# A change to a kernel

A Trainium2 kernel in Tile. Each change is traced through the code before it is run; then its result is given, and at the end why.

## The inputs

From the reference program:

~~~python
D_MODEL = 1024
BATCH = 1
SEQ = 512
DEPTH = 2
HEAD_DIM = 64
N_SLOTS = 8
DILATED_GROUPS = ((128, 1), (512, 4), (2048, 16))
N_GROUPS = len(DILATED_GROUPS)
HALF_SPAN = 64
BLK = 64
ATT_WIDTH = N_SLOTS * HEAD_DIM
QKV_WIDTH = N_GROUPS * 3 * ATT_WIDTH
ALIBI_MAX = 8.0
POOL_WINDOWS = (2, 4, 8, 16)
POOL_GROUP = 128
POOL_WIDTH = len(POOL_WINDOWS) * POOL_GROUP
IN_WIDTH = QKV_WIDTH + POOL_WIDTH + 2 * D_MODEL
D_FF = -(-8 * D_MODEL // (3 * 256)) * 256
ALPHA = (2 * DEPTH) ** 0.25
BETA = (8 * DEPTH) ** -0.25
LN_EPS = 1e-5
N_MOD = 6
kernel_name = "hybrid_dilated_attn_pool_deepnorm_adaln"
_drawn_inputs = setup_inputs
def setup_inputs(seed: int = 0) -> dict:
    key = jax.random.key(seed)
    ks = jax.random.split(key, 20)
    f32 = jnp.float32
    nrm = lambda k, shape, s: jax.random.normal(k, shape, f32) * s
    L = DEPTH
    return {
        "x": nrm(ks[0], (BATCH, SEQ, D_MODEL), 1.0),
        "c": nrm(ks[1], (BATCH, D_MODEL), 1.0),
        "w_ada": nrm(ks[2], (L, D_MODEL, N_MOD * D_MODEL), 0.2 * D_MODEL ** -0.5),
        "b_ada": nrm(ks[3], (L, N_MOD * D_MODEL), 0.01),
        "w_in": nrm(ks[4], (L, D_MODEL, IN_WIDTH), D_MODEL ** -0.5),
        "w_pool_mix": nrm(ks[5], (L, len(POOL_WINDOWS), POOL_GROUP, POOL_GROUP), POOL_GROUP ** -0.5),
        "pool_scale": 1.0 + nrm(ks[6], (L, POOL_WIDTH), 0.1),
        "w_att_out": nrm(ks[7], (L, ATT_WIDTH, D_MODEL), ATT_WIDTH ** -0.5),
        "w_pool_out": nrm(ks[8], (L, POOL_WIDTH, D_MODEL), POOL_WIDTH ** -0.5),
        "w_o": nrm(ks[9], (L, D_MODEL, D_MODEL), BETA * D_MODEL ** -0.5),
        "ln1_g": 1.0 + nrm(ks[10], (L, D_MODEL), 0.05),
        "ln1_b": nrm(ks[11], (L, D_MODEL), 0.02),
        "w_ffn_in": nrm(ks[12], (L, D_MODEL, 2 * D_FF), D_MODEL ** -0.5),
        "w_ffn_out": nrm(ks[13], (L, D_FF, D_MODEL), BETA * D_FF ** -0.5),
        "ln2_g": 1.0 + nrm(ks[14], (L, D_MODEL), 0.05),
        "ln2_b": nrm(ks[15], (L, D_MODEL), 0.02),
    }
def setup_inputs(seed=0):
    import zlib
    import numpy as np
    out = dict(_drawn_inputs(seed))
    spreads = {}
    factors = {'b_ada': 6.908}
    for name, (base, spread) in spreads.items():
        noise = np.random.default_rng([zlib.crc32(name.encode()), seed]).standard_normal(out[name].shape)
        drawn = base * np.exp(spread * noise) if base else spread * noise
        out[name] = __import__('jax').numpy.asarray(drawn.astype(out[name].dtype))
    for name, factor in factors.items():
        out[name] = (out[name] * factor).astype(out[name].dtype)
    return out
~~~

## The kernel

This version passes the check below.

~~~python
import math
from contextlib import ExitStack
import numpy as np
import concourse.bacc as bacc
import concourse.bass as bass
import concourse.tile as tile
from concourse import mybir
from concourse._compat import with_exitstack
from concourse.bass_utils import run_bass_kernel_spmd
F32 = mybir.dt.float32
F32R = mybir.dt.float32r
AF = mybir.ActivationFunctionType
ALU = mybir.AluOpType
D = 1024
S = 512
L = 2
HD = 64
NH = 8
NG = 3
RATES = (1, 4, 16)
SPAN = 64
ATT = NH * HD
WINDOWS = (2, 4, 8, 16)
DFF = 2816
P = 128
KD = D // P
KF = DFF // P
NT = S // P
ALPHA = (2 * L) ** 0.25
EPS = 1e-5
NEG = -1e30
NRES = 5
TAIL_MIX = "g0x8 g1 c0 g1x2 c0x4 g1x5 g2 c1 g2 c1x2 c0 c1 g2 c0 c1 g2x5 c0x2 c1 c2 c1 g3 c0 g3 c1 c2 g3 c2 hx2 g3 h c2 c1 c2 g3 c1 g3x2 h g3 c3x3 h nx2 c2 c3 h c2 c3 c2x2 nx5 c2 nx2 c3 n c3x3 nx2 c3"
TAIL_FFN = "g0 h g1 g0x3 h g0 c0 g2 c0 h c0 g1 h g1x3 g2 c0 c1 g2 c1 g3x2 c1 g2 c0 g2 c1 c0 hx2 c2 h g3 c0x2 g3x2 c0x2 h c2x2 nx2 c1x2 c2x2 nx2 c2 c1 c3 c1x2 c3x2 c1 c3 n c3 c2x3 n c2 nx3 c3 n c3x4 nx6"
TAIL_END = "g0x5 c0x2 g1x5 c0x2 c1x2 g2x5 c1x2 c2x2 e3 c2x2 c3x4"
NBR = 3
NW = 8
def slope(g, h):
    return 2.0 ** (-8.0 * (8 * g + h + 1) / 24.0)
class Net:
    def __init__(self, ctx, tc, a):
        self.tc = tc
        self.nc = tc.nc
        self.a = a
        pool = lambda name, bufs, **k: ctx.enter_context(tc.tile_pool(name=name, bufs=bufs, **k))
        self.cst = pool("cst", 1)
        self.sb = pool("sb", 1)
        self.ps = pool("ps", 1, space=bass.MemoryType.PSUM)
        self.dr = pool("dr", 1, space=bass.MemoryType.DRAM)
        self.n = 0
        self.plan = self.chunks()
        self.raws, self.ready = {}, {}
        self.pos = 0
        self.attn, self.ada, self.later = [], [], []
        self.gate = [[] for _ in range(2 * L)]
        self.scaled = set()
    def chunks(self):
        a, out = self.a, []
        res = lambda k: "w" if k < 4 else "g"
        for l in range(L):
            out += [(a["w_in"][l, k], res(k) if l == 0 else res(7 - k), -1) for k in range(KD)]
            out += [(a["w_in"][l, k], "w") for k in range(8, 12)]
            out += [(a["w_in"][l, k], "w") for k in range(36, 40)]
            out += [(a["w_in"][l, k], "w") for k in range(12, 36)]
            for m in range(8):
                if m % 2 == 0:
                    out.append((a["w_pool_out"][l, m // 2], "w"))
                out.append((a["w_in"][l, 48 + m], "w"))
            for m in range(8):
                if m % 2 == 0:
                    out.append((a["w_att_out"][l, m // 2], "w"))
                out.append((a["w_in"][l, 40 + m], "w"))
            out += [(a["w_o"][l, k], "w" if 3 <= k < 7 else "g", 2 * l) for k in range(KD)]
            out += [(a["w_ffn_in"][l, m], "w" if m < 4 or m >= 2 * NBR else "g", -1 if m < 2 * NBR else None) for m in range(2 * KF)]
            out += [(a["w_ffn_out"][l, k], res(k - KF + NRES) if k >= KF - NRES else "w", 2 * l + 1) for k in range(KF)]
        return out
    def prefetch(self, loads, splits, scales=None):
        n = len(self.plan)
        scales = max(splits, scales or splits)
        loads = max(loads, scales)
        info = lambda i: (self.plan[i] + (None,))[2]
        for i in range(min(n, self.pos + loads)):
            if i not in self.raws and i not in self.ready:
                self.raws[i] = self.chunk(self.plan[i][0])
        for i in range(min(n, self.pos + scales)):
            if i in self.raws and i not in self.scaled and info(i) is not None and info(i) >= 0:
                assert not self.ada
                self.scaled.add(i)
                self.nc.gpsimd.tensor_mul(self.raws[i], self.raws[i], self.gate[info(i)][0])
        for i in range(min(n, self.pos + splits)):
            if i not in self.ready:
                raw = self.raws.pop(i)
                if self.plan[i][1] == "w":
                    hi, lo = (self.t("w", [P, D], F32R, NW) for _ in range(2))
                else:
                    hi, lo = self.g([P, D], F32R), self.g([P, D], F32R)
                self.split(hi, lo, raw, info(i) == -1)
                self.ready[i] = (hi, lo)
    def weights(self, loads=7, splits=3):
        self.prefetch(max(loads, 1), max(splits, 1), loads - 1)
        w = self.ready[self.pos]
        self.ready[self.pos] = True
        self.pos += 1
        return w
    def defer(self, n, fn):
        self.later.append([n, fn])
    def slot(self):
        due, keep = [], []
        for e in self.later:
            e[0] -= 1
            (due if e[0] <= 0 else keep).append(e)
        self.later = keep
        for e in due:
            e[1]()
        self.attn = [g for g in self.attn if next(g, True) is None]
        while self.ada:
            if next(self.ada[0], True) is None:
                break
            self.ada.pop(0)
    def drain(self):
        while self.later or self.attn or self.ada:
            self.slot()
    def name(self, s):
        self.n += 1
        return f"{s}_{self.n}"
    def t(self, tag, shape, dt, bufs):
        return self.sb.tile(shape, dt, tag=tag, name=self.name(tag), bufs=bufs)
    def g(self, shape=(P, 2, S), dt=F32):
        return self.t("g", list(shape), dt, 24)
    def bank(self, tag="mm"):
        return self.ps.tile([P, S], F32, tag=tag, name=self.name(tag), bufs={"mm": 4, "s": 2, "pt": 2}[tag])
    def consts(self):
        nc, a = self.nc, self.a
        self.ident = self.cst.tile([P, P], F32, name="ident")
        self.eps = self.cst.tile([P, 1], F32, name="eps")
        self.silc = self.cst.tile([P, D], F32, name="silc")
        self.tab = self.cst.tile([P, 4, 256], F32, name="tab")
        self.qsc = self.cst.tile([P, 8], F32, name="qsc")
        self.edge = self.cst.tile([P, 4, 2, 8], F32, name="edge")
        self.bcol = self.cst.tile([P, L, 48], F32, name="bcol")
        self.pcol = self.cst.tile([P, L, 4], F32, name="pcol")
        self.mod = self.cst.tile([P, L, 48], F32, name="modc")
        one = self.cst.tile([P, P], F32, name="one")
        row = self.g([1, D])
        nc.vector.memset(self.eps, EPS)
        nc.vector.memset(one, 1.0)
        nc.scalar.dma_start(out=row, in_=a["c"])
        nc.gpsimd.dma_start(out=self.ident, in_=a["k_ident"])
        nc.gpsimd.dma_start(out=self.bcol, in_=a["b_col"])
        b1 = self.bcol[:, :, 0:32].rearrange("p l (k e) -> p l k e", e=2)[:, :, :, 1]
        for b in (b1, self.bcol[:, :, 32:48]):
            nc.gpsimd.tensor_scalar(b, b, 1.0, None, op0=ALU.add)
        nc.scalar.activation(row, row, AF.Silu)
        nc.scalar.activation(self.t("nm", [P, 1], F32, 4), self.eps, AF.Sqrt)
        self.one = one
        self.sbank = [self.bank() for _ in range(2)]
        for hf in range(2):
            nc.tensor.matmul(self.sbank[hf], lhsT=one[0:1], rhs=row[:, hf * S : hf * S + S], start=True, stop=True)
    def warm(self, n):
        for _ in range(n):
            self.nc.tensor.matmul(self.bank()[:, 0:P], lhsT=self.one, rhs=self.one, start=True, stop=True)
    def more_consts(self):
        nc, a = self.nc, self.a
        nc.gpsimd.dma_start(out=self.qsc, in_=a["k_qsc"])
        nc.gpsimd.dma_start(out=self.tab, in_=a["k_tab"])
        nc.gpsimd.dma_start(out=self.edge, in_=a["k_edge"])
        nc.gpsimd.dma_start(out=self.pcol, in_=a["p_col"])
    def chunk(self, src):
        raw = self.t("raw", [P, D], F32, 6)
        self.nc.sync.dma_start(out=raw, in_=src)
        return raw
    def split(self, dst_hi, dst_lo, src, pool=False):
        self.nc.scalar.copy(dst_hi, src)
        (self.nc.gpsimd if pool else self.nc.vector).tensor_sub(dst_lo, src, dst_hi.bitcast(F32))
    def ada_load(self, l, m):
        return self.chunk(self.a["w_ada"][l, m])
    def ada_part(self, l, m, raw):
        self.nc.vector.scalar_tensor_tensor(raw, raw, 1.0, self.silc, op0=ALU.mult, op1=ALU.mult, accum_out=self.mod[:, l, m : m + 1])
    def ada_bias(self, l, m, n):
        c = slice(m, m + n)
        self.nc.vector.tensor_add(self.mod[:, l, c], self.mod[:, l, c], self.bcol[:, l, c])
    def ada_run(self, lc, mc, lg, mg, out):
        nc = self.nc
        cols = [(lc, mc + i) for i in range(16)] if lc < L else []
        jobs = cols + [(lg, mg + i) for i in range(KD)]
        raws = {}
        for i in range(len(jobs) + 1):
            if i < len(jobs):
                raws[i] = self.ada_load(*jobs[i])
            if i >= 1:
                self.ada_part(*jobs[i - 1], raws.pop(i - 1))
            if i and i == len(cols):
                self.ada_bias(lc, mc, 16)
            yield
        self.ada_bias(lg, mg, KD)
        yield
        yield
        pt = self.bank("pt")
        nc.tensor.transpose(pt[0:KD, 0:P], self.mod[:, lg, mg : mg + KD], self.ident)
        gr = self.t("gr", [KD, P], F32, 1)
        nc.vector.tensor_copy(gr, pt[0:KD, 0:P])
        d = self.dr.tile([1, D], F32, tag="dg", name=self.name("dg"), bufs=2)
        nc.gpsimd.dma_start(out=d.rearrange("o (k p) -> (o k) p", k=KD), in_=gr)
        row = self.g([P, D])
        nc.gpsimd.dma_start(out=row, in_=d.broadcast_to([P, D]))
        out.append(row)
    def mm3(self, out, whi, wlo, xhi, xlo, first, last):
        mm = self.nc.tensor.matmul
        mm(out, lhsT=whi, rhs=xhi, start=first, stop=False)
        mm(out, lhsT=whi, rhs=xlo, start=False, stop=False)
        mm(out, lhsT=wlo, rhs=xhi, start=False, stop=last)
    def proj(self, out, w, x, ks, woff=0, cols=slice(None), ends=None):
        hi, lo = w
        a, b = ends or (ks[0], ks[-1])
        for k in ks:
            o = woff + k * P
            xk = x(k)
            self.mm3(out[:, cols], hi[:, o : o + P], lo[:, o : o + P], xk[:, 0, cols], xk[:, 1, cols], k == a, k == b)
    def rstd(self, ss, n=1, scale=1.0 / D):
        nc = self.nc
        r = self.t("rs", [P, n], F32, 4)
        ve = self.t("ve", [P, n], F32, 4)
        tmp = self.t("nt", [P, n], F32, 4)
        nc.scalar.activation(r, ss, AF.Sqrt, bias=self.eps, scale=scale)
        nc.vector.tensor_scalar(ve, ss, -0.5 * scale, -0.5 * EPS, op0=ALU.mult, op1=ALU.add)
        nc.vector.reciprocal(r, r)
        if n == 1:
            nc.vector.scalar_tensor_tensor(tmp, r, ve, r, op0=ALU.mult, op1=ALU.mult)
        else:
            nc.vector.tensor_mul(tmp, r, ve)
            nc.vector.tensor_mul(tmp, tmp, r)
        nc.vector.scalar_tensor_tensor(r, tmp, 1.5, r, op0=ALU.add, op1=ALU.mult)
        return r
    def new_h(self):
        self.hA = [self.t("h", [P, 4, 2, S], F32R, 2) for _ in range(2)]
    def h(self, k):
        return self.hA[k // 4][:, k % 4]
    def h_turn(self, hn):
        nc = self.nc
        pbs = []
        for b in range(2):
            pb = self.bank("s")
            for i in range(4):
                k = 4 * b + i
                nc.tensor.transpose(pb[:, i * P : i * P + P], hn[:, k * P : k * P + P], self.ident)
            pbs.append(pb)
        return pbs
    def first_h(self):
        nc = self.nc
        xin = self.a["x"].rearrange("(r i) d -> r i d", r=NT)
        xs = [self.g([P, D]) for _ in range(NT)]
        for t in range(NT):
            nc.sync.dma_start(out=xs[t], in_=xin[t])
        hnT = [self.g([P, 2, S]) for _ in range(4)]
        hs = [self.g([P, D]) for _ in range(NT)]
        self.araw = {}
        self.first_ada(0, 0)
        self.prefetch(1, 0)
        self.first_ada(1, 0)
        mv = self.t("mv4", [P, NT, 2], F32, 1)
        nm = self.t("nm4", [P, NT], F32, 1)
        rs = {}
        def stat(t):
            st = self.t("bst", [P, 2, 6], F32, 2)
            for i in range(2):
                nc.vector.bn_stats(out=st[:, i, :], in_=xs[t][:, i * S : i * S + S])
            nc.vector.bn_aggr(out=mv[:, t], in_=st)
        def stat_act(t):
            ns = self.t("nm", [P, 1], F32, 4)
            nc.scalar.activation(hs[t], xs[t], AF.Identity, scale=1.0 / D, accum_out=mv[:, t, 0:1])
            nc.scalar.activation(ns, mv[:, t, 0:1], AF.Copy, scale=-(D ** -0.5))
            nc.scalar.activation(hs[t], xs[t], AF.Square, bias=ns, scale=D ** -0.5, accum_out=mv[:, t, 1:2])
        def root(t):
            nc.vector.tensor_scalar(nm[:, t : t + 2], mv[:, t : t + 2, 0], -1.0, None, op0=ALU.mult)
            rs[t // 2] = self.rstd(mv[:, t : t + 2, 1], 2, 1.0)
        def norm(t, eng):
            r = rs[t // 2][:, t % 2 : t % 2 + 1]
            eng.tensor_scalar(hs[t], xs[t], nm[:, t : t + 1], r, op0=ALU.add, op1=ALU.mult)
        late = []
        def turn(t, rest=()):
            for b in range(2):
                pb = self.bank("pt" if b else "s")
                for i in range(4):
                    k = 4 * b + i
                    nc.tensor.transpose(pb[:, i * P : i * P + P], hs[t][:, k * P : k * P + P], self.ident)
                for i in range(2):
                    o = hnT[2 * b + i][:, :, t * P : t * P + P]
                    s = pb[:, i * 2 * P : (i + 1) * 2 * P].rearrange("p (a n) -> p a n", a=2)
                    if (b, i) in rest:
                        late.append((o, s))
                    else:
                        nc.scalar.copy(o, s)
        def silc(hf):
            nc.scalar.copy(self.silc[:, hf * S : hf * S + S], self.sbank[hf])
        stat(0)
        stat(1)
        root(0)
        norm(0, nc.gpsimd)
        norm(1, nc.gpsimd)
        stat_act(2)
        silc(0)
        stat(3)
        root(2)
        silc(1)
        norm(2, nc.vector)
        norm(3, nc.gpsimd)
        turn(0)
        turn(1)
        self.ada_part(0, 0, self.araw[0][0])
        self.ada_part(0, 1, self.araw[0][1])
        self.ada_bias(0, 0, 2)
        turn(2)
        turn(3, ((0, 1), (1, 0), (1, 1)))
        self.warm(9)
        self.prefetch(1, 1)
        return hnT, late
    def first_ada(self, k, stage):
        if stage == 0:
            self.araw[k] = [self.ada_load(0, 2 * k + c) for c in range(2)]
        else:
            for c in range(2):
                self.ada_part(0, 2 * k + c, self.araw[k][c])
            self.ada_bias(0, 2 * k, 2)
    def first_h_tile(self, hnT, k, late=()):
        nc = self.nc
        hh = self.h(k)
        src = hnT[k // 2][:, k % 2, :]
        nc.vector.tensor_scalar(src, src, self.mod[:, 0, 2 * k + 1 : 2 * k + 2], self.mod[:, 0, 2 * k : 2 * k + 1], op0=ALU.mult, op1=ALU.add)
        nc.scalar.copy(hh[:, 0, :], src)
        for o, i in late:
            nc.vector.tensor_copy(o, i)
        nc.vector.tensor_sub(hh[:, 1, :], src, hh[:, 0, :].bitcast(F32))
    def values(self, l, hnT, late=()):
        nc = self.nc
        self.vb = [self.g([P, 2, S]) for _ in range(NT)]
        w, pv = {}, {}
        def part(k, p, g, steps=(0, 1, 2)):
            hh, tk, c = self.h(k), slice(p * P, p * P + P), slice(g * S, g * S + S)
            for i in steps:
                hi, wi = ((0, 0), (1, 0), (0, 1))[i]
                nc.tensor.matmul(pv[p, g], lhsT=hh[:, hi, tk], rhs=w[k][wi][:, c], start=k == 0 and i == 0, stop=k == KD - 1 and i == 2)
        def done(p, g):
            if (p + g) % 2:
                nc.vector.tensor_copy(self.vb[p][:, g, :], pv[p, g])
            else:
                nc.scalar.copy(self.vb[p][:, g, :], pv[p, g])
        if hnT is not None:
            first = [(p, g) for g in range(2) for p in range(NT)][:7]
            for (p, g), tag in zip(first, ["mm"] * 4 + ["s"] * 2 + ["pt"]):
                pv[p, g] = self.bank(tag)
            self.first_h_tile(hnT, 0, late)
            self.first_ada(1, 1)
            for k in range(KD):
                w[k] = self.weights(2, 2 if k + 1 < KD else 1)
                if k + 2 < KD:
                    self.first_ada(k + 2, 0)
                for i in range(3):
                    for p, g in first:
                        part(k, p, g, (i,))
                    if i == 0 and k + 1 < KD:
                        self.first_h_tile(hnT, k + 1)
                if k + 2 < KD:
                    self.first_ada(k + 2, 1)
            for p, g in first:
                done(p, g)
            rest = [(3, 1)]
        else:
            rest = [(p, g) for p in range(NT) for g in range(2)]
        for p, g in rest:
            pv[p, g] = self.bank("pt" if p in (0, 3) else "mm")
            for k in range(KD):
                if k not in w:
                    w[k] = self.weights(4, 1)
                part(k, p, g)
                if hnT is None and k % 4 == 3:
                    yield
            if (p, g) == (3, 1):
                self.prefetch(4, 2)
            done(p, g)
        self.vs = [self.g([P, 2, S]) for _ in range(3)]
        def shifted(j, vp):
            for b, tag in enumerate(("s", "pt")):
                sh = range(4) if b == 0 else range(4, 5)
                pt = self.bank(tag)
                for i, s in enumerate(sh):
                    nc.tensor.transpose(pt[:, i * P : i * P + P], vp[:, s].rearrange("d u c -> d (u c)"), self.ident)
                for i, s in enumerate(sh):
                    o = self.vs[s // 2][:, s % 2, j * P : j * P + P]
                    if i % 2:
                        nc.scalar.copy(o, pt[:, i * P : i * P + P])
                    else:
                        nc.vector.tensor_copy(o, pt[:, i * P : i * P + P])
        for j in range(4):
            self.slot()
            pb = self.bank()
            self.proj(pb, self.weights(), self.h, range(KD))
            self.defer(2, lambda j=j, vp=self.padded(pb): shifted(j, vp))
    def padded(self, pb):
        nc = self.nc
        vp = self.t("kp", [P, 5, 8, 16], F32, 5)
        src = pb.rearrange("d (c u t) -> d t u c", c=16, u=8)
        nc.gpsimd.memset(vp[:, 0, 0:4], 0.0)
        nc.gpsimd.memset(vp[:, 4, 4:8], 0.0)
        nc.scalar.copy(vp[:, 0:4, 4:8], src[:, :, 0:4])
        nc.vector.tensor_copy(vp[:, 1:5, 0:4], src[:, :, 4:8])
        return vp
    def stacked(self, full, his, los):
        nc = self.nc
        sides = (slice(0, 64), slice(64, 128))
        for h, hs in enumerate(sides):
            nc.scalar.copy(his[h][hs], full[hs])
        for h, hs in enumerate(sides):
            nc.vector.tensor_sub(los[h], full[hs], his[h][hs].bitcast(F32))
    def key_tiles(self, pb):
        full = self.padded(pb)
        ks = [self.t("kp", [P, 5, 8, 16], F32R, 5) for _ in range(4)]
        self.stacked(full, ks, (ks[2][0:64], ks[3][64:128]))
        for k in (ks[0], ks[2]):
            self.nc.gpsimd.tensor_copy(k[64:128], k[0:64].bitcast(F32))
        for k in (ks[1], ks[3]):
            self.nc.gpsimd.tensor_copy(k[0:64], k[64:128].bitcast(F32))
        return ks
    def query_tiles(self, pb, j):
        full = self.t("q0", [P, S], F32, 2)
        o = full.rearrange("d (t c) -> d t c", t=4)
        self.nc.scalar.activation(o, pb.rearrange("d (c t) -> d t c", t=4), AF.Copy, scale=self.qsc[:, j : j + 1])
        q = self.g([P, 2, S], F32R)
        self.stacked(full, (q[:, 0], q[:, 1]), (q[64:128, 0], q[0:64, 1]))
        return q
    def pair_queries(self, pb, sc):
        q = self.g([P, 2, S], F32R)
        self.nc.scalar.activation(q[:, 0], pb, AF.Copy, scale=sc)
        self.nc.vector.scalar_tensor_tensor(q[:, 1], pb, sc, q[:, 0].bitcast(F32), op0=ALU.mult, op1=ALU.subtract)
        return q
    def pair_keys(self, pb):
        nc = self.nc
        ks = [self.g([P, NT, 2, P], F32R) for _ in range(2)]
        src = pb.rearrange("d (t k) -> d t k", t=NT)
        sides = (slice(0, 64), slice(64, 128))
        for k in ks:
            for h, hs in enumerate(sides):
                nc.gpsimd.memset(k[hs, :, 1 - h].bitcast(F32), 0.0)
        for h, hs in enumerate(sides):
            nc.scalar.copy(ks[0][hs, :, h], src[hs])
        for h, hs in enumerate(sides):
            nc.vector.tensor_sub(ks[1][hs, :, h], src[hs], ks[0][hs, :, h].bitcast(F32))
        return ks
    def qk(self, l, j):
        out = {}
        for nm in ("q0", "k0", "q1", "k1", "q2", "k2"):
            self.slot()
            pb = self.bank()
            self.proj(pb, self.weights(), self.h, range(KD))
            if nm == "k0":
                out[nm] = self.key_tiles(pb)
            elif nm == "q0":
                out[nm] = self.query_tiles(pb, j)
            elif nm[0] == "q":
                out[nm] = self.pair_queries(pb, self.qsc[:, 4 + j : 5 + j])
            else:
                out[nm] = self.pair_keys(pb)
        return out
    def attention(self, j, x, res):
        nc = self.nc
        st = self.t("st", [P, 2, 4, 2, 2], F32, 2)
        sta = self.t("sta", [P, 4, 2, 2], F32, 2)
        pr, ptr, pvs = {}, {}, {}
        def scores(blk):
            s, tt = divmod(blk, 2)
            pr[blk] = self.g([P, 2, 2, 256])
            sc = [self.bank("s") for _ in range(2)]
            for ti in range(2):
                t = 2 * tt + ti
                tk = slice(t * P, t * P + P)
                mm = nc.tensor.matmul
                for h in range(2):
                    if s == 0:
                        o = sc[h][:, ti * 256 : ti * 256 + 256]
                        q, ks = x["q0"][:, h, tk], x["k0"]
                        k = lambda z: z[:, t : t + 2].rearrange("d b u c -> d (b u c)")
                        mm(o, lhsT=q, rhs=k(ks[h]), start=True, stop=False)
                        mm(o, lhsT=q, rhs=k(ks[2 + h]), start=False, stop=True)
                    else:
                        o = sc[ti][:, h * 256 : h * 256 + 256]
                        q, ks = x[f"q{h + 1}"], x[f"k{h + 1}"]
                        k = lambda z: z[:, t].rearrange("d h k -> d (h k)")
                        self.mm3(o, q[:, 0, tk], q[:, 1, tk], k(ks[0]), k(ks[1]), True, True)
            for ti in range(2):
                t = 2 * tt + ti
                for h in range(2):
                    o = pr[blk][:, h, ti]
                    if s == 0:
                        tb, acc = (0 if t == 0 else 2 if t == 3 else 1), sta[:, t, h]
                        i0, i1, o2 = sc[h][:, ti * 256 : ti * 256 + 256], self.tab[:, tb], o
                    else:
                        acc = st[:, 1, t, h]
                        i0 = sc[ti].rearrange("q (g h k) -> q h g k", g=2, h=2)[:, h]
                        i1, o2 = (z.rearrange("q (g k) -> q g k", g=2) for z in (self.tab[:, 3], o))
                    nc.vector.tensor_tensor_reduce(
                        out=o2, in0=i0, in1=i1, op0=ALU.add, op1=ALU.min,
                        scale=-slope(s, 2 * j + h), scalar=3e38, accum_out=acc[:, 0:1],
                    )
                    nc.scalar.activation(o, o, AF.Exp, bias=acc[:, 0:1], scale=-1.0, accum_out=acc[:, 1:2])
        def transposes(blk):
            ptr[blk] = self.g([P, 2, S])
            if blk < 2:
                for h in range(2):
                    pt = self.bank("pt")
                    for ti in range(2):
                        for b in range(2):
                            c = (2 * ti + b) * P
                            nc.tensor.transpose(pt[:, c : c + P], pr[blk][:, h, ti, b * P : b * P + P], self.ident)
                    if h:
                        nc.vector.tensor_copy(ptr[blk][:, h], pt)
                    else:
                        nc.scalar.copy(ptr[blk][:, h], pt)
            else:
                pt = self.bank("pt")
                for h in range(2):
                    for ti in range(2):
                        c = (2 * h + ti) * P
                        nc.tensor.transpose(pt[:, c : c + P], pr[blk][:, h, ti, 0:P], self.ident)
                o = ptr[blk].rearrange("k h (t b q) -> k (h t) b q", t=2, b=2)
                i = pr[blk].rearrange("q h t (b k) -> q (h t) b k", b=2)
                nc.vector.transpose(o[:, :, 1], i[:, :, 1])
                nc.scalar.copy(o[:, :, 0], pt.rearrange("k (a q) -> k a q", a=4))
        def values(blk):
            s, tt = divmod(blk, 2)
            if tt == 0:
                pvs[s] = self.bank()
            pv = pvs[s]
            for ti in range(2):
                t = 2 * tt + ti
                for b in range(2):
                    for h in range(2):
                        hd = (2 * j + h) * HD
                        c = (2 * ti + b) * P
                        rhs = ptr[blk][:, h, c : c + P]
                        if s == 0:
                            o = pv[64 * h : 64 * h + 64].rearrange("d (c t) -> d t c", t=4)[:, t]
                            v = self.vs[(t + b) // 2][:, (t + b) % 2, hd : hd + HD]
                        else:
                            o = pv[64 * h : 64 * h + 64, t * P : t * P + P]
                            v = self.vb[t][:, b, hd : hd + HD]
                        nc.tensor.matmul(o, lhsT=v, rhs=rhs, start=b == 0, stop=b == 1)
        def exchange():
            d1 = self.dr.tile([P, 16], F32, tag="d1", name=self.name("d1"), bufs=2)
            nc.gpsimd.dma_start(out=d1, in_=sta.rearrange("q t h e -> q (t h e)"))
            nc.gpsimd.dma_start(out=st[:, 0].rearrange("q p h e -> q p (h e)"), in_=d1.rearrange("(p c) (t e) -> (c t) p e", p=4, t=4))
        wt = self.t("wt", [P, 2, 2, 4], F32, 2)
        def weigh():
            nmn = self.t("nmn", [P, 4, 2], F32, 2)
            es = self.t("es", [P, 2, 2, 4], F32, 2)
            z = self.t("z1", [P, 2, 4], F32, 2)
            nc.vector.tensor_tensor(nmn, st[:, 0, :, :, 0], st[:, 1, :, :, 0], op=ALU.min)
            for s in range(2):
                nc.vector.tensor_sub(wt[:, s], nmn.rearrange("q p h -> q h p"), st[:, s, :, :, 0].rearrange("q p h -> q h p"))
            nc.scalar.activation(wt, wt, AF.Exp)
            for s in range(2):
                nc.vector.tensor_mul(es[:, s], wt[:, s], st[:, s, :, :, 1].rearrange("q p h -> q h p"))
            nc.vector.tensor_add(z, es[:, 0], es[:, 1])
            nc.vector.reciprocal(z, z)
            for s in range(2):
                nc.vector.tensor_mul(wt[:, s], wt[:, s], z)
        def spread():
            pt = self.bank("pt")
            nc.tensor.transpose(pt[0:16, 0:P], wt.rearrange("q s h p -> q (s h p)"), self.ident)
            wr = self.t("wr", [16, P], F32, 2)
            nc.vector.tensor_copy(wr, pt[0:16, 0:P])
            d2 = self.dr.tile([2, 2, S], F32, tag="d2", name=self.name("d2"), bufs=2)
            nc.gpsimd.dma_start(out=d2.rearrange("s h (p i) -> (s h p) i", p=4), in_=wr)
            wb = self.g([P, 2, S])
            for h in range(2):
                nc.gpsimd.dma_start(out=wb[64 * h : 64 * h + 64], in_=d2[:, h][None].broadcast_to([64, 2, S]))
            return wb
        def combine(wb):
            for s in range(2):
                nc.vector.tensor_mul(wb[:, s], pvs[s], wb[:, s])
            nc.vector.tensor_add(wb[:, 0], wb[:, 0], wb[:, 1])
            at = self.g([P, 2, S], F32R)
            self.split(at[:, 0], at[:, 1], wb[:, 0])
            res.append(at)
        for i in range(4):
            if i >= 1:
                transposes(i - 1)
            scores(i)
            if i == 2:
                exchange()
            if i == 3:
                values(0)
                values(1)
            yield
        transposes(3)
        weigh()
        yield
        values(2)
        values(3)
        wb = spread()
        yield
        yield
        combine(wb)
    def pooling(self, l, res):
        nc = self.nc
        mix = self.t("q0", [P, 4, P], F32, 2)
        nc.gpsimd.dma_start(out=mix, in_=self.a["w_mix"][l])
        mw = self.g([P, 2, 4, P], F32R)
        self.split(mw[:, 0], mw[:, 1], mix)
        def mixed(g, pp):
            pm = self.bank()
            self.mm3(pm, mw[:, 0, g], mw[:, 1, g], pp[:, 0], pp[:, 1], True, True)
            po = self.g([P, 2, S], F32R)
            sc = self.pcol[:, l, g : g + 1]
            nc.scalar.activation(po[:, 0], pm, AF.Copy, scale=sc)
            nc.vector.scalar_tensor_tensor(po[:, 1], pm, sc, po[:, 0].bitcast(F32), op0=ALU.mult, op1=ALU.subtract)
            res.append(po)
        for g, win in enumerate(WINDOWS):
            self.slot()
            pb = self.bank()
            self.proj(pb, self.weights(), self.h, range(KD))
            E = S + 16
            u = self.g([P, D])
            nc.gpsimd.memset(u[:, 0:8], 0.0)
            nc.gpsimd.memset(u[:, 8 + S : E], 0.0)
            nat = lambda z, p: z.rearrange("c (t u s p) -> c p s t u", t=4, u=8, s=4)[:, p]
            cls = lambda z, p: z.rearrange("c (p s u t) -> c p s t u", p=4, s=4, u=8)[:, p]
            for p in range(4):
                nc.scalar.copy(nat(u[:, 8 : 8 + S], p), cls(pb, p))
            cur = self.g([P, D])
            nc.vector.tensor_add(cur[:, 1:E], u[:, 0 : E - 1], u[:, 1:E])
            lo, hi, sft = 1, E, 1
            for i in range(g):
                nb = self.g([P, D])
                lo, hi = lo + sft, hi - sft
                nc.vector.tensor_add(nb[:, lo:hi], cur[:, lo - sft : hi - sft], cur[:, lo + sft : hi + sft])
                cur = nb
                sft *= 2
            for i in range(2):
                o = cur[:, 8:16] if i == 0 else cur[:, S : S + 8]
                nc.vector.tensor_mul(o, o, self.edge[:, g, i])
            v = u[:, 8 : 8 + S]
            nc.vector.scalar_tensor_tensor(v, cur[:, 8 : 8 + S], 1.0 / win, v, op0=ALU.mult, op1=ALU.subtract)
            pp = self.g([P, 2, S], F32R)
            def parts(cur=cur, v=v, pp=pp, nat=nat, cls=cls):
                for p in range(4):
                    nc.scalar.copy(cls(cur[:, 0:S], p), nat(v, p))
                self.split(pp[:, 0], pp[:, 1], cur[:, 0:S])
            self.defer(1, parts)
            self.defer(3, lambda g=g, pp=pp: mixed(g, pp))
    def gates(self, l, pooled):
        nc = self.nc
        ty = []
        for m in range(8):
            self.slot()
            if m % 2 == 0:
                wp = self.weights()
                tm = self.g([P, 2, S])
                ty += [tm[:, 0], tm[:, 1]]
            pg = self.bank()
            self.proj(pg, self.weights(), self.h, range(KD))
            nc.scalar.activation(ty[m], pg, AF.Sigmoid)
            py = self.bank()
            self.proj(py, wp, lambda k: pooled[k], range(4), woff=(m % 2) * S)
            nc.vector.tensor_mul(ty[m], ty[m], py)
        return ty
    def merge(self, l, att, ty):
        nc = self.nc
        out = []
        for m in range(8):
            self.slot()
            if m % 2 == 0:
                wa = self.weights()
                sg = self.g([P, 2, S])
            pg = self.bank()
            self.proj(pg, self.weights(), self.h, range(KD))
            s = sg[:, m % 2]
            nc.scalar.activation(s, pg, AF.Sigmoid)
            if m == 7:
                self.prefetch(7, 6)
            py = self.bank()
            self.proj(py, wa, lambda k: att[k], range(4), woff=(m % 2) * S)
            nc.vector.tensor_mul(s, s, py)
            nc.vector.tensor_add(s, s, ty[m])
            mg = self.g([P, 2, S], F32R)
            self.split(mg[:, 0], mg[:, 1], s)
            out.append(mg)
        self.drain()
        return out
    def tail(self, src, nres, rows, xsrc, xdst, nxt, script, calls):
        nc = self.nc
        K = len(src)
        tags = ("s", "s", "pt", "pt", "mm", "mm", "mm", "mm")
        acc = [[self.bank(tags[2 * t + hf]) for hf in range(2)] for t in range(NT)]
        def gemm(t, k, w, hfs=(0, 1)):
            hi, lo = w
            tk = slice(t * P, t * P + P)
            mm = nc.tensor.matmul
            for part, ws in ((0, (hi, lo)), (1, (hi,))):
                for wi, wx in enumerate(ws):
                    for hf in hfs:
                        mm(acc[t][hf], lhsT=src[k][:, part, tk], rhs=wx[:, hf * S : hf * S + S],
                               start=k == 0 and part == 0 and wi == 0, stop=k == K - 1 and part == 1)
        for k in range(K - nres):
            w = self.weights()
            for t in range(NT):
                gemm(t, k, w)
        g, b = rows()
        res = {k: self.weights(4, 1) for k in range(K - nres, K)}
        nc.scalar.activation(self.t("nm", [P, 1], F32, 4), self.eps, AF.Sqrt)
        chains, at = {}, [K - nres] * NT
        for tok in script.split():
            tok, n = (tok.split("x") + ["1"])[:2]
            for i in range(int(n)):
                if tok[0] in calls:
                    calls[tok[0]]()
                elif tok[0] == "c":
                    next(chains[int(tok[1])], None)
                else:
                    t = int(tok[1])
                    if t not in chains:
                        x = self.g([P, D])
                        nc.gpsimd.dma_start(out=x, in_=xsrc(t))
                        chains[t] = self.chain(t, acc[t], x, g, b, xdst(t), nxt)
                    if tok[0] == "e":
                        for hf in range(2):
                            for k in range(K - nres, K):
                                gemm(t, k, res[k], (hf,))
                    else:
                        gemm(t, at[t], res[at[t]])
                        at[t] += 1
    def chain(self, t, acc, x, g, b, dst, nxt):
        nc = self.nc
        z, hn = self.g([P, D]), self.g([P, D])
        sm = self.t("sm", [P, 2], F32, 4)
        half = [slice(hf * S, hf * S + S) for hf in range(2)]
        for hf, c in enumerate(half):
            nc.vector.scalar_tensor_tensor(z[:, c], x[:, c], ALPHA, acc[hf], op0=ALU.mult, op1=ALU.add, accum_out=sm[:, hf : hf + 1])
        nm = self.t("nm", [P, 1], F32, 4)
        ss = self.t("ss", [P, 1], F32, 4)
        nc.vector.tensor_scalar(nm, sm[:, 0:1], sm[:, 1:2], -1.0 / D, op0=ALU.add, op1=ALU.mult)
        nc.scalar.activation(hn, z, AF.Square, bias=nm, scale=1.0, accum_out=ss)
        yield
        nc.vector.scalar_tensor_tensor(x, z, nm, g, op0=ALU.add, op1=ALU.mult)
        yield
        r = self.rstd(ss)
        yield
        if nxt is None:
            for c in half:
                nc.vector.scalar_tensor_tensor(z[:, c], x[:, c], r, b[:, c], op0=ALU.mult, op1=ALU.add)
                nc.sync.dma_start(out=dst[:, c], in_=z[:, c])
            return
        sm2 = self.t("sm", [P, 2], F32, 4)
        nc.vector.scalar_tensor_tensor(z, x, r, b, op0=ALU.mult, op1=ALU.add, accum_out=sm2[:, 0:1])
        nc.gpsimd.dma_start(out=dst, in_=z)
        nm = self.t("nm", [P, 1], F32, 4)
        ss = self.t("ss", [P, 1], F32, 4)
        nc.vector.tensor_scalar(nm, sm2[:, 0:1], -1.0 / D, None, op0=ALU.mult)
        nc.scalar.activation(hn, z, AF.Square, bias=nm, scale=1.0, accum_out=ss)
        yield
        r = self.rstd(ss)
        nc.vector.tensor_mul(nm, nm, r)
        nc.scalar.activation(hn, z, AF.Identity, bias=nm, scale=r)
        yield
        pbs = self.h_turn(hn)
        yield
        tmp = [self.t("q0", [P, 4, P], F32, 2) for _ in range(2)]
        l, which = nxt
        for q in range(2):
            for i in range(4):
                m = 16 * which + 8 * q + 2 * i
                sh, sc = self.mod[:, l, m : m + 1], self.mod[:, l, m + 1 : m + 2]
                nc.vector.tensor_scalar(tmp[q][:, i, :], pbs[q][:, i * P : i * P + P], sc, sh, op0=ALU.mult, op1=ALU.add)
            nc.scalar.copy(self.hA[q][:, :, 0, t * P : t * P + P], tmp[q])
            yield
        for q in range(2):
            hh = self.hA[q][:, :, :, t * P : t * P + P]
            nc.vector.tensor_sub(hh[:, :, 1], tmp[q], hh[:, :, 0].bitcast(F32))
            yield
    def rows(self, l, i):
        nc = self.nc
        g = self.g([P, D])
        b = self.g([P, D])
        nc.gpsimd.dma_start(out=g, in_=self.a[f"ln{i}_g"][l : l + 1, :].broadcast_to([P, D]))
        nc.gpsimd.dma_start(out=b, in_=self.a[f"ln{i}_b"][l : l + 1, :].broadcast_to([P, D]))
        return g, b
    def ffn_in(self, l, br):
        nc = self.nc
        gt = [None] * KF
        def fin(m, pa, pb):
            tmp = self.g([P, 2, S])
            nc.scalar.activation(tmp[:, 0], pa, AF.Silu)
            nc.vector.tensor_mul(tmp[:, 1], tmp[:, 0], pb)
            gt[m] = self.g([P, 2, S], F32R)
            self.split(gt[m][:, 0], gt[m][:, 1], tmp[:, 1])
        for i in range(2 * NBR):
            self.proj(br[i][1], br[i][0], self.h, range(KD), cols=slice(256, 512))
            if i % 2:
                self.prefetch(4, (i + 1) // 2)
                fin(i // 2, br[i - 1][1], br[i][1])
        for m in range(NBR, KF):
            pq = []
            for i in range(2):
                self.slot()
                pb = self.bank()
                self.proj(pb, self.weights(), self.h, range(KD))
                pq.append(pb)
            fin(m, *pq)
        return gt
    def run(self):
        a = self.a
        self.consts()
        xs = [self.dr.tile([NT, P, D], F32, name=f"xs{i}") for i in range(3)]
        xin = a["x"].rearrange("(r i) d -> r i d", r=NT)
        xout = a["out"].rearrange("(r i) d -> r i d", r=NT)
        xsrc = [lambda t: xin[t]] + [lambda t, s=s: s[t] for s in xs]
        xdst = [lambda t, s=s: s[t] for s in xs] + [lambda t: xout[t]]
        hnT, late = self.first_h()
        self.new_h()
        for l in range(L):
            if l == 0:
                for _ in self.values(0, hnT, late):
                    pass
                self.more_consts()
            else:
                for _ in vals:
                    pass
            pooled, att = [], []
            self.pooling(l, pooled)
            self.ada.append(self.ada_run(l, 16, l, 32, self.gate[2 * l]))
            for j in range(4):
                x = self.qk(l, j)
                self.attn.append(self.attention(j, x, att))
            ty = self.gates(l, pooled)
            merged = self.merge(l, att, ty)
            self.new_h()
            br = []
            def bridge():
                for i in range(2 * NBR):
                    pb = self.bank("mm" if i >= 2 else "pt")
                    for ks in (range(4), range(4, 8)):
                        self.proj(pb, br[i][0], self.h, ks, cols=slice(0, 256), ends=(0, 7))
                        if ks[-1] == 7:
                            br[i] = (br[i][0], pb)
                        yield
            pre = bridge()
            calls = {"h": lambda: br.append((self.weights(4, 1), None)), "n": lambda: next(pre)}
            self.tail(merged, KD, lambda: self.rows(l, 1), xsrc[2 * l], xdst[2 * l], (l, 1), TAIL_MIX, calls)
            self.ada.append(self.ada_run(l + 1, 0, l, 40, self.gate[2 * l + 1]))
            gt = self.ffn_in(l, br)
            self.drain()
            if l + 1 < L:
                self.new_h()
            ahead = iter(range(1, 20))
            more = l + 1 < L
            vals = self.values(l + 1, None) if more else None
            calls = {"h": lambda: self.prefetch(4, min(8, next(ahead))), "n": lambda: next(vals)}
            self.tail(gt, NRES, lambda: self.rows(l, 2), xsrc[2 * l + 1], xdst[2 * l + 1],
                      (l + 1, 0) if more else None, TAIL_FFN if more else TAIL_END, calls)
@with_exitstack
def encoder(ctx: ExitStack, tc: tile.TileContext, a):
    with tc.manual_schedule():
        Net(ctx, tc, a).run()
def constants():
    ident = np.eye(P, dtype=np.float32)
    tab = np.zeros((4, P, 256), np.float32)
    row, col = np.arange(P)[:, None], np.arange(256)[None, :]
    for v, t in enumerate((0, 1, 3)):
        qt = 128 * t + 16 * (row % 8) + 4 * (row // 8 % 4) + row // 32
        kt = 128 * t - 64 + 16 * (col // 16) + 4 * (col % 4) + col // 4 % 4
        d = np.abs(kt - qt)
        ok = (d <= SPAN) & (kt >= 0) & (kt < S)
        tab[v] = np.where(ok, -d, NEG)
    step = lambda z: 32 * (z % 4) + 4 * (z // 4 % 8) + z // 32 % 4
    d = np.abs(step(col) - step(row))
    r21 = slope(2, 0) / slope(1, 0)
    tab[3] = np.where(col < 128, np.where(d <= SPAN, -4.0 * d, NEG), np.where(d % 4 == 0, -4.0 * r21 * d, NEG))
    qsc = np.zeros((P, 8), np.float32)
    for s in range(2):
        for j in range(4):
            for h in range(2):
                qsc[64 * h : 64 * h + 64, 4 * s + j] = HD**-0.5 / slope(s, 2 * j + h)
    edge = np.ones((4, 2, 8), np.float32)
    t = np.arange(S)
    for g, w in enumerate(WINDOWS):
        cnt = np.clip(t + w // 2, 0, S) - np.clip(t - w // 2, 0, S)
        edge[g, 0], edge[g, 1] = w / cnt[:8], w / cnt[-8:]
    c = np.ascontiguousarray
    return {
        "k_ident": ident,
        "k_tab": c(tab.transpose(1, 0, 2)),
        "k_qsc": qsc,
        "k_edge": c(np.broadcast_to(edge, (P, 4, 2, 8))),
    }
def layout(i):
    c = np.ascontiguousarray
    i = {k: np.asarray(v) for k, v in i.items()}
    w_in = i["w_in"]
    tile_m = lambda w: w.reshape(L, KD, P, -1, P).transpose(0, 3, 2, 1, 4).reshape(L, -1, P, D)
    qkv = w_in[:, :, : 9 * ATT].reshape(L, D, NG, 3, 4, P)
    v12 = qkv[:, :, 1:, 2].reshape(L, KD, P, 2 * ATT)
    v0 = tile_m(c(qkv[:, :, 0, 2]).reshape(L, D, ATT))
    qk = tile_m(c(qkv[:, :, :, :2].transpose(0, 1, 4, 2, 3, 5)).reshape(L, D, 24 * P))
    rest = tile_m(w_in[:, :, 9 * ATT :])
    out_w = lambda w: w.reshape(L, 4, P, 4, 2, P).transpose(0, 3, 2, 4, 1, 5).reshape(L, 4, P, D)
    f = i["w_ffn_in"].reshape(L, D, 2, KF, P).transpose(0, 1, 3, 2, 4).reshape(L, D, 2 * DFF)
    ada = i["w_ada"].reshape(L, D, 6, KD, P).transpose(0, 2, 3, 4, 1)
    cols = ada[:, [0, 1, 3, 4]].reshape(L, 2, 2, KD, P, D).transpose(0, 1, 3, 2, 4, 5)
    ada = np.concatenate([cols.reshape(L, 32, P, D), ada[:, [2, 5]].reshape(L, 16, P, D)], axis=1)
    b_ada = i["b_ada"].reshape(L, 6, KD, P)
    b_col = b_ada[:, [0, 1, 3, 4]].reshape(L, 2, 2, KD, P).transpose(0, 1, 3, 2, 4).reshape(L, 32, P)
    b_col = np.concatenate([b_col, b_ada[:, [2, 5]].reshape(L, 16, P)], axis=1).transpose(2, 0, 1)
    return {
        "x": c(i["x"].reshape(4, 8, 4, 4, D).transpose(3, 2, 1, 0, 4).reshape(S, D)),
        "c": c(i["c"].reshape(1, D)),
        "w_ada": c(ada),
        "b_col": c(b_col),
        "w_in": c(np.concatenate([v12, v0, qk, rest], axis=1)),
        "w_mix": c(i["w_pool_mix"].transpose(0, 2, 1, 3)),
        "p_col": c(i["pool_scale"].reshape(L, 4, P).transpose(2, 0, 1)),
        "w_att_out": c(out_w(i["w_att_out"])),
        "w_pool_out": c(out_w(i["w_pool_out"])),
        "w_o": c(i["w_o"].reshape(L, KD, P, D)),
        "ln1_g": c(i["ln1_g"]),
        "ln1_b": c(i["ln1_b"]),
        "w_ffn_in": c(tile_m(f)),
        "w_ffn_out": c(i["w_ffn_out"].reshape(L, KF, P, D)),
        "ln2_g": c(i["ln2_g"]),
        "ln2_b": c(i["ln2_b"]),
        **constants(),
    }
def kernel(**inputs):
    arrays = layout(inputs)
    nc = bacc.Bacc("TRN2", target_bir_lowering=False, num_devices=1, dynamic_dma_scratch_size=8192)
    a = {}
    for n, v in arrays.items():
        a[n] = nc.dram_tensor(n, v.shape, mybir.dt.from_np(v.dtype), kind="ExternalInput").ap()
    a["out"] = nc.dram_tensor("out", (S, D), F32, kind="ExternalOutput").ap()
    with tile.TileContext(nc) as tc:
        encoder(tc, a)
    r = run_bass_kernel_spmd(nc, [arrays], core_ids=[0])
    return np.ascontiguousarray(r.results[0]["out"].reshape(4, 4, 8, 4, D).transpose(3, 2, 1, 0, 4)).reshape(1, S, D)
~~~

## The check

Each version is built for the chip and then run in the instruction-level simulator with its race detector on. The run must end, and the outputs must be finite and agree with the reference within bounds. A version can fail by a data race, a semaphore race, a deadlock, NaN or inf, wrong values, a read of memory that it has not written, or a refusal by the build. The simulator fills memory that was never written with NaN and refuses most reads of bytes that still belong to an earlier tile. Tile gives a tile its slot at its first write; tiles of one tag take their slots in the order in which the code first writes them, while other ready work may be reordered; a deadlock over slots is found when the kernel is built. The race detector takes semaphore waits and drains, with what follows from them, as order. Queue order serves between TensorE's matmuls and transposes, except in the row-tile case below; on another engine it does not order a compute instruction's write after an earlier compute instruction's read, whatever the distance. It also counts as data races, when nothing orders them, two engines on one PSUM bank and 32-partition quadrant, reads included; two matmuls from different row tiles of one tiling mode into one bank and quadrant; and two Pool instructions in which different Q7 cores both read or both write the same 16 partitions, the cores being counted from each operand's start partition. A wait on an engine's compute instruction covers its earlier compute instructions. Most reads of SBUF or PSUM bytes last written under another tensor's name are refused, padding included.

## Change 1, to the kernel above

~~~diff
--- before.py
+++ after.py
@@ -112,7 +112,7 @@
         self.later = keep
         for e in due:
             e[1]()
-        self.attn = [g for g in self.attn if next(g, True) is None]
+        self.attn = [g for g in self.attn[::-1] if next(g, True) is None][::-1]
         while self.ada:
             if next(self.ada[0], True) is None:
                 break
@@ -140,7 +140,7 @@
         self.bcol = self.cst.tile([P, L, 48], F32, name="bcol")
         self.pcol = self.cst.tile([P, L, 4], F32, name="pcol")
         self.mod = self.cst.tile([P, L, 48], F32, name="modc")
-        one = self.cst.tile([P, P], F32, name="one")
+        one = self.cst.tile([P, P + 48], F32, name="one")[:, 0:P]
         row = self.g([1, D])
         nc.vector.memset(self.eps, EPS)
         nc.vector.memset(one, 1.0)
@@ -257,7 +257,7 @@
         self.first_ada(0, 0)
         self.prefetch(1, 0)
         self.first_ada(1, 0)
-        mv = self.t("mv4", [P, NT, 2], F32, 1)
+        mv = self.t("mv4", [P, 80 + 2 * NT], F32, 1)[:, 0 : 2 * NT].rearrange("p (t e) -> p t e", e=2)
         nm = self.t("nm4", [P, NT], F32, 1)
         rs = {}
         def stat(t):
@@ -578,8 +578,8 @@
                 nc.vector.tensor_mul(wb[:, s], pvs[s], wb[:, s])
             nc.vector.tensor_add(wb[:, 0], wb[:, 0], wb[:, 1])
             at = self.g([P, 2, S], F32R)
-            self.split(at[:, 0], at[:, 1], wb[:, 0])
-            res.append(at)
+            nc.scalar.copy(at[:, 0], wb[:, 0])
+            return at
         for i in range(4):
             if i >= 1:
                 transposes(i - 1)
@@ -598,7 +598,10 @@
         wb = spread()
         yield
         yield
-        combine(wb)
+        at = combine(wb)
+        yield
+        nc.vector.tensor_sub(at[:, 1], wb[:, 0], at[:, 0].bitcast(F32))
+        res.append(at)
     def pooling(self, l, res):
         nc = self.nc
         mix = self.t("q0", [P, 4, P], F32, 2)
~~~

### Trace

1. Hunks in order.
 - `slot`: the `self.attn` generators are stepped newest first; list order is restored afterwards.
 - `consts`: `one` becomes a [P, 176] tile viewed as [P, 128] (cst pool).
 - `first_h`: `mv4` becomes 88 floats wide, with the first 8 viewed as (t e).
 - `combine`: it writes only `at[:, 0]` by ScalarE and returns `at`.
 - end of `attention`: one more `yield`, then VectorE writes `at[:, 1]` from `wb[:, 0]`, then `res.append(at)`. This touches tag "g", 24 slots of 4096 bytes.

2. Space. `one` grows 192 bytes and `mv4` 320 bytes per partition. Tags: g 98304, w 32768, raw 24576, h 32768, kp 12800, q0 4096, together 205312. Constants were 512+4+4096+4096+32+256+384+32+384+512 = 10308. Small tags: nm 16, mv4 32, nm4 16, bst 96, rs, ve and nt 96, sm 32, ss 16, gr 512, st 256, sta 128, wt 128, nmn 64, es 128, z1 64, wr 1024, together 2608. Padding the small tiles to 32 bytes adds about 600. The old total is near 218830 and the new near 219340. The limit is about 224 KiB minus the 8192 bytes of `dynamic_dma_scratch_size=8192`, that is about 221,000. It fits.

3. Views. `memset(one, 1.0)` writes the 128 columns that `one[0:1]` and `warm` read; the other 48 are never read. In `mv`, element (t, e) is column 2t+e. `bn_aggr(out=mv[:, t])` writes two columns, `stat_act` writes each as an accumulator, and `root` reads `mv[:, t : t + 2, 0]`. Every read column is written, and the 80 spare ones stay untouched. Closed.

4. When does `att` fill? By `next` number: 1 scores(0); 2 transposes(0), scores(1); 3 transposes(1), scores(2), exchange; 4 transposes(2), scores(3), values(0), values(1); 5 transposes(3), weigh; 6 values(2), values(3), spread; 7 nothing; 8 combine; 9 the new subtraction and append. Pair 3 is appended after the last `qk`, takes nexts 1 to 8 in the eight `gates` slots, and next 9 in the slot at the head of `merge` m=0, ahead of `lambda k: att[k]`. Pairs finish six slots apart, so the order in `att` holds. The new subtraction reads fp32 SBUF tiles both starting at partition 0, written by ScalarE and VectorE earlier in code. Index and operand checks close.

5. Does the later subtraction disturb PSUM? `pvs` is read by the two `tensor_mul` lines in next 8. With the reversal these follow the newer pair's next 2, which takes only s and pt banks, and the newer pair takes its first mm bank in next 4. No bank is held to a point where its release sits behind its claimant.

6. The remaining question is tag "g": `wb` now lives one slot longer, and the newer pair claims tiles before the older one releases. Tiles per pair x: q0 1, q1 1, q2 1, k1 2, k2 2, seven in all. For blk < 2, the last reader of `pr[blk]` is the TensorE transpose, which precedes the first write of `ptr[blk]`, so `ptr` can take the place of `pr`. `q0` dies at scores(1), the other six at scores(3).

7. A middle trip, `qk(l, 3)`, pair 2 newer and pair 1 older. Held: vb 4, vs 3, pooled 4, att of pair 0, x of pair 2 seven, wb of pair 1: 20. Slot 1 adds pr0 (21), then the new q0 (22). Slot 2: ptr0 replaces pr0, pr1 makes 23, old q0 leaves (22), then combine adds `at` (23), and `wb` stays. Slot 3: ptr1 replaces pr1 (23), pr2 makes 24. It fits exactly, then the subtraction frees `wb`. With fewer finished pairs, earlier trips hold less. No deadlock in this phase.

8. The last trip, `gates`, pair 3 newer and pair 2 older. Held at entry: vb 4, vs 3, pooled 4, att of pairs 0 and 1, x of pair 3 seven, wb of pair 2: 21. m=0: pr0 (22), `tm` (23). m=1: ptr0 replaces pr0 (23), pr1 (24), q0 leaves (23), combine adds `at` (24); `wb` remains for the subtraction. m=2, pair 3 first: ptr1 replaces pr1 (24). Then scores(2) writes pr2 first through VectorE's `tensor_tensor_reduce(out=o2, ...)`, which needs a 25th slot.

9. Can any of the 24 leave meanwhile? They are vb 4, vs 3, pooled 4, three `at`, six of x, wb, ptr0, ptr1, tm.
 - vb, vs, ptr0 and ptr1 wait for values() in next 4, behind transposes(2) on TensorE, which reads pr2.
 - The six x tiles wait for scores(3), also behind transposes(2) on TensorE.
 - pooled and tm serve until later gates and `merge`; `at` serves merge.
 - wb waits for `nc.vector.tensor_sub(at[:, 1], wb[:, 0], ...)`, which the reversal puts after scores(2)'s reduces in VectorE's own order.
 If VectorE keeps the written order, the subtraction cannot pass a reduce that waits for a slot. The cycle is pr2 → wb's release → the subtraction → the reduce that writes pr2.

10. Does the count agree with the passing code? There, combine at m=1 ran first and freed `wb` in the same slot, so pr2 at m=2 was the 24th tile: exactly full. The next `tm` was a 25th, but ScalarE writes it after pr2's Exp, so transposes(2) and scores(3) still run on TensorE and free six x tiles. The constant 24 fits the count.

11. Could the subtraction be placed earlier? `with tc.manual_schedule():` encloses the whole network, and its scripted token order implies that the written order is kept. On that reading, the cycle is closed on every run. Steps 2 to 5 leave no competing fault. Forecast: the build stops in layer 0's gates with a slot deadlock on tag "g", the remaining doubt being reordering or a miscounted tile.

Verdict before the run: it deadlocks (chance of passing: 8 in 100).

### Result

The version deadlocked.

~~~text
DeadlockException: Deadlock detected!
Tile raw_518_2938 (needed by I-2939, InstDMACopy from kernel.py::170) is waiting for a slot of tag 'raw' of pool 'sb' (bufs=6); all of that tag's slots are held by raw_459_2588, raw_470_2651, raw_475_2659, raw_487_2743, raw_498_2828, raw_503_2836.
Tile g_494_2801 (needed by I-2816, InstCustomDveAnt from kernel.py::499) is waiting for a slot of tag 'g' of pool 'sb' (bufs=24); all of that tag's slots are held by g_108_588, g_109_589, g_110_590, g_168_950, g_180_1013, g_189_1066, g_201_1124, g_325_1829, g_404_2278, g_427_2405, g_439_2490, g_440_2491, g_451_2555, g_456_2581, g_462_2618, g_463_2619, g_473_2657, g_479_2704, g_485_2739, g_491_2788, g_55_246, g_56_247, g_57_248, g_58_249.
If the tiles on a line above must be live at the same time, raise bufs= for their tag or give some of them another tag.
  line 940, in kernel: with tile.TileContext(nc) as tc:
~~~

## Trying a fix

Steps 8 and 9 found this: g_494, written at line 499 by the reduce, is pr2 of pair 3 in gates m=2. All 24 slots of "g" are held, `wb` (likely g_456) among them. The subtraction must precede scores(2); dropping the idle `yield` keeps reversal and split.

~~~diff
--- before.py
+++ after.py
@@ -598,5 +598,4 @@
         wb = spread()
         yield
-        yield
         at = combine(wb)
         yield
~~~

combine moves to next 7 and the subtraction to next 8. In gates m=0, pr0, `at` and `tm` give 24. At m=1, ptr0 follows pr0 and pr1 takes the slot of q0, whose last matmuls come first; then `wb` leaves, 23. At m=2 pr2 is the 24th, as in the passing code. Middle trips peak no higher, and mm banks leave earlier. The risk is the exact fit at m=0 and m=1, should a holder be uncounted. Chance of passing: 88 in 100.

The patched version passed the check.

The pass confirms that the reversal and the split subtraction can stand together once `combine` comes one step earlier; the patched version was not run on a chip. The patch cures the fault by changing when `wb` is released, and adds no wait. It gives up the idle step between the DMAs of `spread` and `combine`. By the count, stepping the older pair first would also free `wb` in time, but would undo the reversal; that was not run.

## Why change 1 failed

A tile's slot comes free only after its last reader, and under `with tc.manual_schedule():` VectorE's instructions keep the written order, so a reader written behind a reduce that waits for a slot cannot release its own tile while no other holder can go either. The change puts the last read of `wb` in next 9, in the slot of the newer pair's `scores(2)` and, by the reversal, behind its reduces; the other 23 tiles also wait on work behind those reduces. The line about raw_518 follows from this: the VectorE subtraction that last reads raw_459 is written in gates m=2, behind the same reduces. Before the change, `self.split(...)` inside `combine` read `wb` for the last time in next 8, one slot before the newer pair's `scores(2)`, so the stepping order within a slot did not matter.

On a chip. The build stops while the instructions are being ordered, so no program exists and nothing reaches a chip.

The trace in hindsight. Steps 8 and 9 decided it. Some reasons in the trace were false, though its conclusions held. Step 9 had vb wait for `values()` in next 4, but `values(0)` and `values(1)` read only `self.vs`; vb is read by `values(2)` and `values(3)` in next 6, which is also behind transposes(2). Step 6 said that the last transpose of `pr[blk]` precedes the first write of `ptr[blk]`, but the ScalarE copy of h=0 is written before the transposes of h=1; `ptr` can still take the place of `pr`, because those transposes use another pt bank and do not wait for that copy. Steps 7 and 8 counted pr1 before `q0` left, but the matmuls of `scores(1)`, the last to read `q0`, come before the reduce that writes pr1, so pr1 can take that slot. The totals at the end of each step are unchanged.

Step 11 rested on a guess that `with tc.manual_schedule():` keeps the written order; the deadlock supports it. The result settles its doubt about reordering or a miscounted tile. Step 2 put the padding at about 600 bytes. Recounted it is 684, which makes the new total 219424, still below about 221,000, and the patched version bears the fit out. The trace named no second fault, and none showed.

To carry over. When a change moves a tile's last read into a later step of interleaved generators, recount the live tiles of its tag at each step. Check whether that read now waits, on its own engine or through another, for the first write that needs the freed slot.
